# A change to a kernel

A Trainium2 kernel in raw Bass. Each change is traced through the code before it is run; then its result is given, and at the end why.

## The inputs

From the reference program:

~~~python
D_MODEL = 1024
BATCH = 1
SEQ = 512
DEPTH = 2
DN_HEADS = 8
DN_HEAD_DIM = 128
DN_WIDTH = DN_HEADS * DN_HEAD_DIM
DN_CONV = 4
DN_CHUNK = 64
SWA_Q_HEADS = 16
SWA_KV_HEADS = 2
SWA_HEAD_DIM = 64
SWA_GROUP = SWA_Q_HEADS // SWA_KV_HEADS
SWA_WIDTH = SWA_Q_HEADS * SWA_HEAD_DIM
SWA_KV_WIDTH = SWA_KV_HEADS * SWA_HEAD_DIM
WINDOW = 128
SWA_BLOCK = 128
ROPE_THETA = 500000.0
ROPE_DIM = SWA_HEAD_DIM // 4
D_FF = 2816
FFN_CONV = 3
EPS = 1e-6
IN_SIZES = (3 * DN_WIDTH, DN_WIDTH, DN_HEADS, DN_HEADS, SWA_WIDTH, SWA_KV_WIDTH, SWA_KV_WIDTH, D_MODEL, D_MODEL)
IN_TOTAL = 4 * DN_WIDTH + 2 * DN_HEADS + SWA_WIDTH + 2 * SWA_KV_WIDTH + 2 * D_MODEL
DEPTH_2 = 1
CHUNK = 64
LEFT_CHUNKS = 8
BAND_CHUNKS = LEFT_CHUNKS + 1
BAND = BAND_CHUNKS * CHUNK
N_HEADS = 8
HEAD_DIM = 64
ATTN_WIDTH = N_HEADS * HEAD_DIM
MAX_REL = 128
N_REL = CHUNK + MAX_REL
ATTN_SCALE = 1.0 / math.sqrt(HEAD_DIM)
NEG_INF = -1e30
SSM_WIDTH = 512
SSM_GROUP = 16
SSM_GROUPS = SSM_WIDTH // SSM_GROUP
def setup_inputs(seed=0):
    out = dict(first_inputs(seed))
    for name, value in second_inputs(seed + 1).items():
        if name != "x":
            out[name + "_2"] = value
    return out
def setup_inputs(seed=0):
    import zlib
    import numpy as np
    out = dict(_drawn_inputs(seed))
    spreads = {}
    factors = {'norm_mix': 4.42,
     'dn_norm': 6.836,
     'swa_q_norm': 8.0,
     'swa_k_norm': 8.0,
     'swa_sinks': 4.686,
     'norm_ffn': 2.903,
     'ffn_conv_b': 4.975,
     'norm_gain_2': 8.0,
     'rel_bias_2': 8.0,
     'ssm_a_re_2': 64.0,
     'ssm_a_im_2': 64.0,
     'ssm_log_dt_2': 64.0,
     'ssm_b_re_2': 64.0,
     'ssm_b_im_2': 64.0,
     'ssm_c_re_2': 64.0,
     'ssm_c_im_2': 64.0,
     'b_glu_2': 60.488,
     'gate_bias_2': 45.395,
     'final_gain_2': 7.925}
    for name, (base, spread) in spreads.items():
        noise = np.random.default_rng([zlib.crc32(name.encode()), seed]).standard_normal(out[name].shape)
        drawn = base * np.exp(spread * noise) if base else spread * noise
        out[name] = __import__('jax').numpy.asarray(drawn.astype(out[name].dtype))
    for name, factor in factors.items():
        out[name] = (out[name] * factor).astype(out[name].dtype)
    return out
~~~

## The kernel

This version passes the check below. Parts that the changes do not touch are left out, as marked.

~~~python
import math
from contextlib import ExitStack
import numpy as np
import concourse.bass as bass
from concourse import mybir
F32 = mybir.dt.float32
F32R = mybir.dt.float32r
I32 = mybir.dt.int32
ALU = mybir.AluOpType
ACT = mybir.ActivationFunctionType
AX_X = mybir.AxisListType.X
ds = bass.ds
P = 128
D, T, DEPTH = 1024, 512, 2
KD, TT = D // P, T // P
# ... lines 16 to 22 left out
GA_COL = SV_COL + 128
GB_COL = GA_COL + D
HD = 64
# ... lines 26 to 30 left out
NH2 = 8
N_REL = 192
NG, GC, NS = 32, 16, 64
ST = NG * NS // P
# ... lines 35 to 76 left out
    at, n = {}, 0
    for name, a in parts.items():
        at[name] = (n, a.shape[1])
        n += a.shape[1]
    return np.ascontiguousarray(np.concatenate([a.astype(np.float32) for a in parts.values()], 1)), at
ADA, TM, SW, QKV, SO, Z, DN, WO, UP, DOWN, SLABS = 0, 8, 9, 14, 26, 30, 34, 38, 42, 64, 76
N_ADA, N_REST = TM - ADA, 16
G_TM, G_SW, G_QKV, G_SO, G_GB, G_GA, G_Z, G_DN, G_WO, G_UP, G_DOWN = 0, 2, 12, 36, 44, 52, 60, 68, 76, 84, 128
RING = 2
BANKS = 4
DOWN_K = (8, 7, 7)
# ... lines 88 to 92 left out
    bank, use, used = {}, {}, [0] * BANKS
    for gt in range(G_DOWN + 8):
        bank[gt] = gt % 3 if G_QKV <= gt < G_SO or G_GB <= gt < G_Z else gt % BANKS
# ... lines 96 to 98 left out
def build(nc, d, out):
    _, where = constants()
    n_const = where[SECOND][0]
    with ExitStack() as ctx:
# ... lines 103 to 108 left out
        ident, ones = const("ident"), const("ones")
# ... lines 110 to 113 left out
        pv = sb("pv", [P, 3 * P])
# ... lines 115 to 126 left out
        hh, hl = (nc.alloc_sbuf_tensor_at(n, [P, KD, T], F32R, offset=after_arena + (8 + 8 * e) * 4 * T)
                  for e, n in enumerate(("hh", "hl")))
        SPLIT_SQ, SPLIT_WK, SPLIT_W = 32, 40, 52
        ps = [ctx.enter_context(nc.psum_tensor(f"ps{b}", [P, T], F32)) for b in range(8)]
        half_pi, eps = const("half_pi"), const("eps")
# ... lines 132 to 184 left out
            def gemm(pe, gt, rhs, nk=KD, i=0, per=0, weights=None, m=P, k0=0, k1=None, ready=None):
                k1 = nk if k1 is None else k1
                if k0 == 0:
                    pe.wait_ge(low_made, gt + 1 + i * per)
                    if use[gt] > 0:
                        pe.wait_ge(evacuated[bank[gt]], use[gt] + i * (per // BANKS))
                w_high, w_low = weights or halves(gt, nk)
                for k in range(k0, k1):
                    if ready is not None:
                        pe.wait_ge(ready, k + 1)
                    for w, r in ((w_high, rhs[0]), (w_high, rhs[1]), (w_low, rhs[0])):
                        ins = nc.tensor.matmul(ps[bank[gt]][0:m, :], w[:, k, :], r[:, k, :],
                                               start=(k == 0 and w is w_high and r is rhs[0]),
                                               stop=(k == nk - 1 and w is w_low))
                if k1 == nk:
                    ins.then_inc(part_made, 1)
# ... lines 201 to 205 left out
        def norm(sem, name, gains, shifts, whole=None):
# ... lines 207 to 249 left out
            def sem(name):
                s = st.enter_context(nc.semaphore(name))
                setup_sems.append(s.num)
                return s
# ... lines 254 to 314 left out
        with ExitStack() as st:
            layer_sems = []
            def sem(name):
                s = st.enter_context(nc.semaphore(name))
                layer_sems.append(s.num)
                return s
# ... lines 321 to 436 left out
            with nc.Fori(0, DEPTH) as l:
# ... lines 438 to 667 left out
                NU, LAG, QKV_TILES, SILU = 8, 3, 24, 4
# ... lines 669 to 766 left out
                        def after(u):
                            dve.wait_ge(a_exp, 3 * u + 3)
                            nc.vector.tensor_tensor(st_(u, 4), st_(u, 3), st_(u, 1), ALU.add).then_inc(a_mid, 1)
                            dve.wait_ge(a_mid, 2 * u + 1)
                            nc.vector.reciprocal(st_(u, 5), st_(u, 4)).then_inc(a_mid, 1)
                            dve.wait_ge(a_mid, 2 * u + 2)
                            for j in range(2):
                                half = s1(u)[:, width(u) * j:width(u) * (j + 1)]
                                ins = nc.vector.tensor_scalar(half, half, st_(u, 5)[:, j:j + 1], None, ALU.mult)
                            ins.then_inc(a_post, 1)
# ... lines 777 to 814 left out
                        def copies(u):
                            act.wait_ge(a_tp, u + 1)
                            if u >= 2:
                                act.wait_ge(a_out, u - 1)
                            nc.scalar.activation(turned(u)[:, 0:2 * width(u)], ps[6][:, 0:2 * width(u)], ACT.Copy).then_inc(a_tc, 1)
                        def store(w):
                            m, t, bank_ = stored(w)
                            act.wait_ge(a_out, 2 * w + 2)
                            nc.scalar.activation(o_swa[0][:, m, t], bank_, ACT.Copy).then_inc(a_high, 1)
# ... lines 824 to 952 left out
                NEG, KDS, GS = (small[:, 144 + 32 * n:176 + 32 * n] for n in range(3))
# ... lines 954 to 1568 left out
                with nc.Block() as block:
# ... lines 1570 to 1601 left out
                    def _(dve):
                        with dve.Fori(0, 2) as i:
                            for pair in range(2):
                                for e in range(2):
# ... lines 1606 to 1608 left out
                                    nc.vector.scalar_tensor_tensor(out=xs, in0=ps[bank[gt]][:, :].unsqueeze(1),
                                                                   scalar=mod[:, ds(40 + 4 * i + m, 1)], in1=xs,
                                                                   op0=ALU.mult, op1=ALU.add).then_inc(evacuated[bank[gt]], 1)
                nc.multi_engine_barrier(list(nc.engines), sems_to_clear=range(min(layer_sems), max(layer_sems) + 1))
        U2, Q2, K2, V2, ZA2, GA2, ZS2, GLU2, AO2, GS2, SO2, WO2, SLABS2 = 0, 2, 4, 6, 8, 10, 14, 16, 20, 24, 28, 32, 36
        T_U, T_Q, T_K, T_V, T_ZA, T_GA, T_ZS, T_GLU, T_AO, T_GS, T_SO, T_WO, TILES2 = (
            2 * n for n in (U2, Q2, K2, V2, ZA2, GA2, ZS2, GLU2, AO2, GS2, SO2, WO2, SLABS2))
# ... lines 1616 to 1622 stand in the diff
        with ExitStack() as st:
            def sem(name):
                return st.enter_context(nc.semaphore("b_" + name))
            landed = [sem(f"landed{s}") for s in range(RING)]
            high_made, low_made, part_made = sem("high_made"), sem("low_made"), sem("part_made")
            evacuated = [sem(f"evacuated{b}") for b in range(BANKS)]
            bank, use, used = gemm_banks_2()
            make_high, make_low, stage_high, stage_low, gemm, by_token = products(
# ... lines 1631 to 1637 left out
            def load_slab_2(sp, n):
                if n >= RING:
                    sp.wait_ge(low_made, 2 * (n - RING + 1))
                first = max(f for f in (U2, Q2, K2, V2, ZA2, GA2, ZS2, GLU2, AO2, GS2, SO2, WO2) if f <= n)
                if first in A_W:
                    src = cols2(d["w_in_2"], A_W[first] + 256 * (n - first))
                else:
                    w = {GLU2: "w_glu_2", AO2: "w_attn_out_2", SO2: "w_ssm_out_2", WO2: "w_out_2"}[first]
                    src = cols2(d[w], 256 * (n - first))
                sp.dma_start(slot(n, depth(n)), src).then_inc(landed[n % RING], 16)
# ... lines 1648 to 1650 left out
            def region(name, first, n, dt=F32):
                return nc.alloc_sbuf_tensor_at("b_" + name, [P, n, T], dt, offset=at_arena + first * 4 * T)
            def tile(a):
                return tiles[a][:, 0, :]
# ... lines 1655 to 1670 left out
            POWERS, CH = 9, 8
# ... lines 1672 to 1678 left out
            dt_row, dt_wide = tile(12)[0:16, P:P + 2], tile(12)[0:16, 2 * P:3 * P]
# ... lines 1680 to 1690 left out
            near_w = x_flat.rearrange("p (g m) -> p g m", g=NG)
            cos_n, sin_n, mag_n = (flat(m, 35 + 2 * n, ST * NCH).rearrange("p (s n) -> p s n", s=ST)
                                   for n, m in enumerate(("cos_n", "sin_n", "mag_n")))
            uc = flat("uc", 41, NG * NCH).rearrange("p (g n) -> p g n", g=NG)
            u_turn = region("u_turn", 45, 4)[:, :, :]
            w_c = [flat(f"w_c{n}", 45 + 2 * n, ST * NCH).rearrange("p (s n) -> p s n", s=ST) for n in range(2)]
# ... lines 1697 to 1699 left out
# ... lines 1700 to 1706 stand in the diff
            glu_at = (16, 17, 26, 49, 50, 51, 43, 44)
            ssm = region("ssm_high", 45, 4, F32R)[:, :, :], region("ssm_low", 27, 4, F32R)[:, :, :]
# ... lines 1709 to 1715 stand in the diff
                    ("rel_away", (NH2, 384)), ("bias_away", (P, 4, T)), ("u_away", (4, P, T)),
                    ("k_away", (NG * GC, N_K)), ("y_away", (4, P, T))))
            s_rows, s_b, s_c, s_rel, s_far, s_scr, s_tab, s_dtin, s_const, x_out, x_back = (
                sem("s_" + s) for s in ("rows", "b", "c", "rel", "far", "scr", "tab", "dtin", "const", "xout", "xback"))
            s_turned, s_vec, s_step, s_act, s_pad, s_ttr, s_wide, s_dt = (
                sem("s_" + s) for s in ("turned", "vec", "step", "act", "pad", "ttr", "wide", "dt"))
            n_squared, n_summed, n_rs, n_scaled, n_high, n_low = (
                sem("n_" + s) for s in ("squared", "summed", "rs", "scaled", "high", "low"))
            s_flip, s_bias, s_masked, bias_out, bias_in = (
                sem(s) for s in ("flip", "bias", "masked", "bias_out", "bias_in"))
# ... lines 1726 to 1733 stand in the diff
            g_gelu, g_high, g_low, a_times, a_high, a_low, ga_sig, zs_silu, g_mid, g_glu, o_high, o_low, ma_made = (
# ... lines 1735 to 1764 stand in the diff
                        at += n
                    sp.dma_start(rows2[at:at + 8, :], d["final_gain_2"].rearrange("(k p) -> k p", p=P)).then_inc(s_rows, 16)
                    for n, name in enumerate(("ssm_a_re_2", "ssm_a_im_2")):
                        sp.dma_start(rows2[VEC + 16 * n:VEC + 16 * n + 16, :],
                                     d[name].rearrange("a (s r) p -> (a s) (r p)", r=2)).then_inc(s_rows, 16)
# ... lines 1770 to 1772 left out
# ... lines 1773 to 1778 stand in the diff
# ... lines 1779 to 1826 left out
# ... lines 1827 to 1837 stand in the diff
                    for gt in range(TILES2):
# ... lines 1839 to 1849 stand in the diff
# ... lines 1850 to 1886 left out
                    def drive():
                        pe.wait_ge(uc_in, 16 * CH)
                        pe.wait_ge(e_kept, 8)
                        for hf in range(2):
                            for n in range(2):
                                for s in range(8 * hf, 8 * hf + 8):
                                    for r in range(2):
                                        ins = nc.tensor.matmul(
                                            ps[4 + 2 * n + hf][NS * r:NS * r + NS, (s % 8) * NCH:(s % 8 + 1) * NCH],
                                            drive_w[n][:, s, NS * r:NS * r + NS], uc[:, 2 * s + r, :], start=True, stop=True)
# ... lines 1897 to 1909 stand in the diff
                                        ins = nc.tensor.matmul(ps[4 + 2 * hf + r][:, c0 + 1:c0 + NCH],
                                                               read_w[n][rows_, s, 1:POWERS, :].rearrange("p j q -> p (j q)"),
# ... lines 1912 to 1917 stand in the diff
                    for gt in range(2, T_GA):
# ... lines 1919 to 1921 left out
                        if gt == T_U + 3:
                            pe.wait_ge(s_tab, 16)
                            pe.wait_ge(s_vec, 1)
                            pe.wait_ge(s_pad, 4)
                            pe.wait_ge(n_rs, 1)
# ... lines 1927 to 1933 stand in the diff
                        elif gt == T_K + 3:
                            drive()
# ... lines 1936 to 1979 stand in the diff
# ... lines 1980 to 1985 left out
                    for gt in range(T_SO, T_WO):
# ... lines 1987 to 2010 stand in the diff
                    exp_ln_tables()
                    for k in range(KD):
# ... lines 2013 to 2032 stand in the diff
                    act.wait_ge(s_act, 5)
                    nc.scalar.activation(COS, ABS, ACT.Sin, bias=half_pi, scale=-1.0).then_inc(s_act, 1)
# ... lines 2035 to 2038 left out
                    def keep_turned(gt):
                        act.wait_ge(v_turned, gt - T_V + 1)
                        c0 = P * (gt - T_V)
# ... lines 2042 to 2048 left out
                    for gt in range(T_GA):
# ... lines 2050 to 2086 left out
                        elif gt == T_ZA + 1:
                            for b in range(4):
                                act.wait_ge(z_y, b + 1)
                                nc.scalar.activation(uc.rearrange("p (s r) n -> p r s n", r=2)[:, b % 2, 8 * (b // 2):8 * (b // 2) + 8, :],
# ... lines 2091 to 2119 stand in the diff
                            if j == 0:
# ... lines 2121 to 2160 left out
                    for t in range(KD):
# ... lines 2162 to 2164 left out
                        act.wait_ge(l_added, t + 1)
                        if t >= 2:
# ... lines 2167 to 2179 stand in the diff
                    def step(ins):
# ... lines 2181 to 2192 left out
                    for n in range(2):
# ... lines 2194 to 2197 left out
                                                                 scalar=1.0 - 2.0 * n, in1=mask, op0=ALU.mult, op1=ALU.mult)
# ... lines 2199 to 2204 stand in the diff
                    step(nc.vector.tensor_scalar(MAG8, MAG, float(CH), None, ALU.mult))
                    step(nc.vector.tensor_scalar(TURNS, THETA, 1 / TWO_PI, ROUNDER, ALU.mult, ALU.add))
                    step(nc.vector.tensor_scalar(TURNS, TURNS, -ROUNDER, None, ALU.add))
                    for part in TURN:
# ... lines 2209 to 2223 stand in the diff
                    step(nc.vector.tensor_tensor(CYC8, CYC8, TURNS, ALU.subtract))
# ... lines 2225 to 2316 left out
                    for hf in range(2):
                        h8 = slice(8 * hf, 8 * hf + 8)
                        re, im = (ps[4 + 2 * n + hf][:, :].rearrange("p (s n) -> p s n", n=NCH) for n in range(2))
                        dve.wait_ge(z_drive, 2 * hf + 2)
                        dve.wait_ge(z_step, made[0])
                        for out_, t, b in ((0, cos_n, re), (1, sin_n, im), (2, cos_n, im), (3, sin_n, re)):
                            done = unrolled(nc.vector.tensor_tensor(prod[out_], t[:, h8, :], b, ALU.mult))
# ... lines 2324 to 2329 stand in the diff
                        whole_w = w_c[n].rearrange("p s n -> p (s n)")
                        done = unrolled(nc.vector.tensor_tensor_scan(whole_w, mag_n.rearrange("p s n -> p (s n)"), whole_w, 0.0,
                                                                     ALU.mult, ALU.add))
                    for hf in range(2):
# ... lines 2334 to 2337 left out
                        dve.wait_ge(z_step, done)
                        unrolled(nc.vector.tensor_tensor(w_c[0][:, h8, :], prod[0], prod[1], ALU.subtract))
                        done = unrolled(nc.vector.tensor_tensor(w_c[1][:, h8, :], prod[2], prod[3], ALU.add))
# ... lines 2341 to 2377 stand in the diff
                                nc.vector.tensor_tensor(y_split[1][:, a, :], y2[:, a, :], y_split[0][:, a, :], ALU.subtract
                                                        ).then_inc(g_low, 1)
# ... lines 2380 to 2386 stand in the diff
                        split_low(*attn, za, t, a_high, a_low)
# ... lines 2388 to 2416 left out
                    for t in range(KD):
                        gt = T_WO + t
                        dve.wait_ge(part_made, gt + 1)
# ... lines 2420 to 2429 stand in the diff
    from concourse import mybir as _mybir
    from concourse.bass_utils import run_bass_kernel_spmd as _run
    nc = _bacc.Bacc("TRN2", target_bir_lowering=False, num_devices=1)
    table, _ = constants()
# ... lines 2434 to 2442 left out
~~~

## The check

Each version is built for the chip and then run in the instruction-level simulator with its race detector on. The run must end, and the outputs must be finite and agree with the reference within bounds. A version can fail by a data race, a semaphore race, a deadlock, NaN or inf, wrong values, a read of memory that it has not written, or a refusal by the build. The simulator fills memory that was never written with NaN and refuses most reads of bytes that still belong to an earlier tile. The race detector takes semaphore waits and drains, with what follows from them, as order. Queue order serves between TensorE's matmuls and transposes, except in the row-tile case below; on another engine it does not order a compute instruction's write after an earlier compute instruction's read, whatever the distance. It also counts as data races, when nothing orders them, two engines on one PSUM bank and 32-partition quadrant, reads included; two matmuls from different row tiles of one tiling mode into one bank and quadrant; and two Pool instructions in which different Q7 cores both read or both write the same 16 partitions, the cores being counted from each operand's start partition. A wait on an engine's compute instruction covers its earlier compute instructions. Most reads of SBUF or PSUM bytes last written under another tensor's name are refused, padding included.

## Change 1, to the kernel above

~~~diff
--- before.py
+++ after.py
@@ -1616,7 +1616,7 @@
         def gemm_banks_2():
             bank, use, used = {}, {}, [0] * BANKS
             for gt in range(TILES2):
-                bank[gt] = gt % 3 if T_GA <= gt < T_GLU else gt % BANKS
+                bank[gt] = gt % 3 if T_GA <= gt < T_GLU or gt >= T_WO else gt % BANKS
                 use[gt] = used[bank[gt]]
                 used[bank[gt]] += 1
             return bank, use, used
@@ -1700,7 +1700,6 @@
             za, zs = region("za", 27, 4)[:, :, :], region("zs", 12, 4)[:, :, :]
             bias_home = region("bias_home", 31, 4)[:, :, :]
             bias_tab = bias_home.rearrange("p a (b k) -> p (a b) k", k=2 * P)
-            sc_at, tn_at = (16, 17, 49, 50), (26, 51)
             y_turn, y2 = region("y_turn", 22, 4)[:, :, :], region("y2", 45, 4)[:, :, :]
             y_split = region("y_high", 22, 4, F32R)[:, :, :], region("y_low", 18, 4, F32R)[:, :, :]
             attn = region("attn_high", 0, 4, F32R)[:, :, :], region("attn_low", 31, 4, F32R)[:, :, :]
@@ -1709,7 +1708,8 @@
             ma, gs = region("ma", 35, 8)[:, :, :], region("gs", 4, 8)[:, :, :]
             merged = region("merged_high", 18, 8, F32R)[:, :, :], region("merged_low", 35, 8, F32R)[:, :, :]
             ga = x
-            normed = region("normed", 0, 8)[:, :, :]
+            gained = region("gained", 0, 8)[:, :, :]
+            root_mean = lists[:, 300:304]
             rows_out = region("rows_out", 27, 8)[:, :, :].rearrange("p (t a) c -> p t (a c)", t=TT)
             rel_away, bias_away, u_away, k_away, y_away = (
                 nc.dram_tensor(name, shape, F32, kind="Internal").ap() for name, shape in (
@@ -1726,8 +1726,8 @@
             u_kept, u_out, uc_in, k_mm, k_kept, k_out, near_in = (
                 sem(s) for s in ("u_kept", "u_out", "uc_in", "k_mm", "k_kept", "k_out", "near_in"))
             read_made, drive_made, e_turned, e_kept = (sem(s) for s in ("read_made", "drive_made", "e_turned", "e_kept"))
-            z_ph, z_trig, z_drive, z_step, z_h, z_y, z_yc, y_out, y_in = (
-                sem("z_" + s) for s in ("ph", "trig", "drive", "step", "h", "y", "yc", "yout", "yin"))
+            z_ph, z_trig, z_drive, z_step, z_h, z_y, z_yc, y_out, y_in, z_taken = (
+                sem("z_" + s) for s in ("ph", "trig", "drive", "step", "h", "y", "yc", "yout", "yin", "taken"))
             v_kept, v_turned = sem("v_kept"), sem("v_turned")
             t_sc, t_pre, t_exp, t_mid, t_post, t_tp, t_tc, t_out, t_done = (
                 sem("t_" + s) for s in ("sc", "pre", "exp", "mid", "post", "tp", "tc", "out", "done"))
@@ -1735,30 +1735,28 @@
                 sem(s) for s in ("g_gelu", "g_high", "g_low", "a_times", "a_high", "a_low", "ga_sig", "zs_silu", "g_mid",
                                  "g_glu", "o_high", "o_low", "ma_made"))
             m_times, m_sum, m_high, m_low = (sem("m_" + s) for s in ("times", "sum", "high", "low"))
-            l_added, l_squared, l_summed, l_rs, l_scaled, l_turned, l_copied, l_stored = (
-                sem("l_" + s) for s in ("added", "squared", "summed", "rs", "scaled", "turned", "copied", "stored"))
-            units = [(b, n) for b in range(TT) for n in range(NH2)]
-            LAG2 = 3
-            at_pre, pre_total = {}, 0
-            for n, (b, _) in enumerate(units):
-                at_pre[n] = pre_total
-                pre_total += 3 + (b >= 2)
+            l_added, l_squared, l_summed, l_rs, l_gained, l_turned, l_left, l_right, l_stored = (
+                sem("l_" + s) for s in ("added", "squared", "summed", "rs", "gained", "turned", "left", "right", "stored"))
+            pairs2 = [(b, w) for b in range(TT) for w in range(NH2 // 2)]
+            LAG2 = 2
             GELU_AT = T_GA + 5
-            def st2(u, n):
-                return lists[:, 320 + 8 * (u % 4) + n:320 + 8 * (u % 4) + n + 1]
-            def score(u, a, b):
-                return tile(sc_at[u % 4])[:, a:b]
-            def turned2(u, a, b):
-                return tile(tn_at[u % 2])[:, a:b]
-            def value_bank(u):
-                return ps[7 if u // 2 % 2 else 3]
+            sc_home = [region(f"scores{e}", 35 + 2 * e, 2) for e in range(3)]
+            tn_home = [region(f"turned{e}", a, 2) for e, a in enumerate((16, 49))]
+            def width2(u):
+                return P * (pairs2[u][0] + 1)
+            def pre_of(u):
+                return sum(6 if b >= 2 else 4 for b, _ in pairs2[:u])
+            def st2(u, n, w=2):
+                return lists[:, 320 + 8 * (u % 4) + 2 * n:320 + 8 * (u % 4) + 2 * n + w]
+            def score(u, e, a, b):
+                return sc_home[u % 3][:, e, a:b]
+            def turned2(u, e, a, b):
+                return tn_home[u % 2][:, e, a:b]
             def steps_of(gt):
-                return range(3 * (gt - T_GA), 3 * (gt - T_GA) + 3)
+                return range(2 * (gt - T_GA), 2 * (gt - T_GA) + 2)
             with nc.Block() as block:
                 @block.sync
                 def _(sp):
-                    for n in range(RING):
-                        load_slab_2(sp, n)
                     at = 0
                     for name, n in (("norm_gain_2", 8), ("ssm_d_2", 4), ("b_glu_2", 8), ("gate_bias_2", 16)):
                         sp.dma_start(rows2[at:at + n, :], d[name].rearrange("a (k p) -> (a k) p", p=P)).then_inc(s_rows, 16)
@@ -1773,6 +1771,8 @@
                     for n, name in enumerate(("ssm_c_re_2", "ssm_c_im_2")):
                         sp.dma_start(c_raw[n].rearrange("p (a q) -> p a q", a=4),
                                      d[name].rearrange("l (a g) c p -> (g c) (l a) p", a=4)).then_inc(s_c, 16)
+                    for n in range(RING):
+                        load_slab_2(sp, n)
                     for n, name in enumerate(("ssm_b_re_2", "ssm_b_im_2")):
                         sp.dma_start(b_raw[n].rearrange("p (s c) -> p s c", c=GC),
                                      d[name].rearrange("a (s r) p c -> (r p) (a s) c", r=2)).then_inc(s_b, 16)
@@ -1827,11 +1827,11 @@
                     for n in range(27, SLABS2):
                         load_slab_2(sp, n)
                     sp.wait_ge(s_far, 16)
-                    for n in range(2 * TT):
-                        a, t = n // TT, n % TT
-                        sp.wait_ge(l_copied, n + 1)
-                        sp.dma_start(out[0, t * P:(t + 1) * P, a * T:(a + 1) * T], rows_out[:, t, a * T:(a + 1) * T]
-                                     ).then_inc(l_stored, 16)
+                    for t in range(TT):
+                        for a, copied in enumerate((l_left, l_right)):
+                            sp.wait_ge(copied, t + 1)
+                            sp.dma_start(out[0, t * P:(t + 1) * P, a * T:(a + 1) * T], rows_out[:, t, a * T:(a + 1) * T]
+                                         ).then_inc(l_stored, 16)
                     sp.wait_ge(l_stored, 16 * 2 * TT)
                 @block.gpsimd
                 def _(pool):
@@ -1839,11 +1839,12 @@
                         make_low(pool, nc.gpsimd, gt // 2, gt % 2, gt, depth(gt // 2))
                 @block.tensor
                 def _(pe):
-                    pe.wait_ge(s_rows, 16 * 7)
-                    nc.tensor.transpose(ps[4][:, 0:76], rows2[0:76, :], ident[0:76, 0:76])
-                    pe.wait_ge(s_dt, 1)
-                    nc.tensor.transpose(ps[4][:, 76:92], dt_wide, ident[0:16, 0:16]).then_inc(s_turned, 1)
                     for k in range(KD):
+                        if k == 6:
+                            pe.wait_ge(s_rows, 16 * 7)
+                            nc.tensor.transpose(ps[4][:, 0:76], rows2[0:76, :], ident[0:76, 0:76])
+                            pe.wait_ge(s_dt, 1)
+                            nc.tensor.transpose(ps[4][:, 76:92], dt_wide, ident[0:16, 0:16]).then_inc(s_turned, 1)
                         pe.wait_ge(n_squared, k + 1)
                         nc.tensor.matmul(ps[7][:, :], ones, tile(40 + k % 2), start=(k == 0), stop=(k == KD - 1)
                                          ).then_inc(n_summed, 1)
@@ -1897,13 +1898,15 @@
                                 ins.then_inc(z_drive, 1)
                     def read_out():
                         pe.wait_ge(near_in, 16 * CH)
-                        for hf in range(2):
+                        def near(hf):
+                            for s in range(8 * hf, 8 * hf + 8):
+                                for r in range(2):
+                                    nc.tensor.matmul(ps[4 + 2 * hf + r][:, (s % 8) * NCH:(s % 8 + 1) * NCH],
+                                                     near_w[:, 2 * s + r, :], uc[:, 2 * s + r, :], start=(s % 8 == 0), stop=False)
+                        def far_of(hf):
                             pe.wait_ge(z_h, hf + 1)
                             for s in range(8 * hf, 8 * hf + 8):
                                 c0 = (s % 8) * NCH
-                                for r in range(2):
-                                    nc.tensor.matmul(ps[4 + 2 * hf + r][:, c0:c0 + NCH], near_w[:, 2 * s + r, :],
-                                                     uc[:, 2 * s + r, :], start=True, stop=False)
                                 for n in range(2):
                                     for r in range(2):
                                         rows_ = slice(NS * r, NS * r + NS)
@@ -1912,6 +1915,11 @@
                                                                w_c[n][rows_, s, 0:NCH - 1], start=False, stop=(n == 1))
                                         if n == 1 and s % 8 == 7:
                                             ins.then_inc(z_y, 1)
+                        pe.wait_ge(z_taken, 2)
+                        near(0)
+                        near(1)
+                        far_of(0)
+                        far_of(1)
                     def values_by_token(gt):
                         pe.wait_ge(v_kept, gt - T_V + 1)
                         by_token(ps[bank[gt]], v_rows[gt % 2]).then_inc(v_turned, 1)
@@ -1927,7 +1935,7 @@
                             for a in range(4):
                                 nc.tensor.matmul(ps[4 + a][:, :], const2("flip"), flipped[:, a, :], start=True, stop=True
                                                  ).then_inc(s_flip, 1)
-                        elif gt == T_Q + 2:
+                        elif gt == T_Q + 3:
                             find_taps()
                         elif gt in (T_K, T_K + 2):
                             turn_drive((gt - T_K) // 2)
@@ -1936,44 +1944,47 @@
                         elif gt == T_V + 3:
                             read_out()
                     def scores(u):
-                        b, n = units[u]
-                        r, w = HD * (n % 2), P * (b + 1)
-                        if u >= 2:
-                            pe.wait_ge(t_pre, at_pre[u - 2] + 1 + (units[u - 2][0] >= 2))
-                        nc.tensor.matmul(ps[4 + u % 2][:, 0:w], q2[r:r + HD, n // 2, b * P:(b + 1) * P],
-                                         k2[r:r + HD, n // 2, 0:w], start=True, stop=True).then_inc(t_sc, 1)
+                        b, w = pairs2[u]
+                        if u >= 1:
+                            pe.wait_ge(t_pre, pre_of(u) - 2)
+                        for e in range(2):
+                            ins = nc.tensor.matmul(ps[4 + e][:, 0:width2(u)], q2[HD * e:HD * e + HD, w, b * P:(b + 1) * P],
+                                                   k2[HD * e:HD * e + HD, w, 0:width2(u)], start=True, stop=True)
+                            ins.then_inc(t_sc, 1)
                     def turn(u):
-                        pe.wait_ge(t_post, u + 1)
+                        pe.wait_ge(t_post, 2 * u + 2)
                         if u >= 1:
-                            pe.wait_ge(t_tc, u)
-                        for m in range(units[u][0] + 1):
-                            ins = nc.tensor.transpose(ps[6][:, m * P:(m + 1) * P], score(u, m * P, (m + 1) * P), ident)
-                        ins.then_inc(t_tp, 1)
+                            pe.wait_ge(t_tc, 2 * u)
+                        for e in range(2):
+                            for m in range(pairs2[u][0] + 1):
+                                ins = nc.tensor.transpose(ps[6 + e][:, m * P:(m + 1) * P], score(u, e, m * P, (m + 1) * P), ident)
+                            ins.then_inc(t_tp, 1)
                     def values(u):
-                        b, n = units[u]
-                        r = HD * (n % 2)
-                        pe.wait_ge(t_tc, u + 1)
-                        if n % 2 == 0 and u >= 4:
-                            pe.wait_ge(t_done, u // 2 - 1)
+                        b, w = pairs2[u]
+                        pe.wait_ge(t_tc, 2 * u + 2)
+                        if u >= 1:
+                            pe.wait_ge(t_done, u)
                         for m in range(b + 1):
-                            ins = nc.tensor.matmul(value_bank(u)[r:r + HD, 0:P], v2[:, m, n * HD:(n + 1) * HD],
-                                                   turned2(u, m * P, (m + 1) * P), start=(m == 0), stop=(m == b))
+                            for e in range(2):
+                                ins = nc.tensor.matmul(ps[3][HD * e:HD * e + HD, 0:P],
+                                                       v2[:, m, (2 * w + e) * HD:(2 * w + e + 1) * HD],
+                                                       turned2(u, e, m * P, (m + 1) * P), start=(m == 0), stop=(m == b))
                         ins.then_inc(t_out, 1)
                     def step(u):
-                        if u < len(units):
+                        if u < len(pairs2):
                             scores(u)
-                        if LAG2 <= u < len(units) + LAG2:
+                        if LAG2 <= u < len(pairs2) + LAG2:
                             turn(u - LAG2)
-                        if u >= LAG2 + 1:
+                        if LAG2 < u <= len(pairs2) + LAG2:
                             values(u - LAG2 - 1)
                     pe.wait_ge(z_yc, 4)
                     for b in range(BANKS):
                         pe.wait_ge(evacuated[b], use[T_GA - BANKS + b] + 1)
                     for gt in range(T_GA, T_GLU):
                         for j, u in enumerate(steps_of(gt)):
-                            gemm(pe, gt, (hh, hl), k0=3 * j, k1=min(3 * j + 3, KD))
+                            gemm(pe, gt, (hh, hl), k0=4 * j, k1=4 * j + 4)
                             step(u)
-                    pe.wait_ge(t_done, len(units) // 2)
+                    pe.wait_ge(t_done, len(pairs2))
                     pe.wait_ge(g_low, 4)
                     for gt in range(T_GLU, T_AO):
                         gemm(pe, gt, y_split, nk=4)
@@ -1987,24 +1998,32 @@
                         gemm(pe, gt, ssm, nk=4)
                     def total(k):
                         pe.wait_ge(l_squared, k + 1)
-                        nc.tensor.matmul(ps[7][:, :], ones, tile(43 + k % 2), start=(k == 0), stop=(k == KD - 1)
-                                         ).then_inc(l_summed, 1)
+                        for t in range(TT):
+                            ins = nc.tensor.matmul(ps[3][:, t:t + 1], tile(43 + k % 2)[:, t * P:(t + 1) * P], ones[:, 0:1],
+                                                   start=(k == 0 and t == 0), stop=(k == KD - 1))
+                        ins.then_inc(l_summed, 1)
+                    def turn_out(k, t, bank_):
+                        return nc.tensor.transpose(bank_[:, (k % 4) * P:(k % 4 + 1) * P], gained[:, k, t * P:(t + 1) * P], ident)
                     for t in range(KD):
                         gemm(pe, T_WO + t, merged, ready=m_low if t == 0 else None)
-                        if t >= 1:
+                        if t == 0:
+                            pe.wait_ge(evacuated[3], used[3])
+                        else:
                             total(t - 1)
+                        if 1 <= t <= 4:
+                            pe.wait_ge(l_gained, t)
+                            for n in range(TT):
+                                ins = turn_out(t - 1, n, ps[4 + n])
+                            ins.then_inc(l_turned, 1)
                     total(KD - 1)
-                    for n in range(2 * TT):
-                        a, t = n // TT, n % TT
-                        if n == 0:
-                            for b in range(BANKS):
-                                pe.wait_ge(evacuated[b], used[b])
-                        if n >= 4:
-                            pe.wait_ge(l_copied, n - 3)
-                        pe.wait_ge(l_scaled, 4 * a + 4)
-                        for k in range(4):
-                            ins = nc.tensor.transpose(ps[n % 4][:, k * P:(k + 1) * P], normed[:, 4 * a + k, t * P:(t + 1) * P],
-                                                      ident)
+                    for n in range(TT):
+                        if n < 3:
+                            pe.wait_ge(evacuated[n], used[n])
+                        else:
+                            pe.wait_ge(l_rs, 2)
+                        pe.wait_ge(l_gained, KD)
+                        for k in range(4, KD):
+                            ins = turn_out(k, n, ps[n])
                         ins.then_inc(l_turned, 1)
                 @block.scalar
                 def _(act):
@@ -2013,20 +2032,20 @@
                         if k >= 2:
                             act.wait_ge(n_summed, k - 1)
                         nc.scalar.activation(tile(40 + k % 2), x[:, k, :], ACT.Square).then_inc(n_squared, 1)
+                    act.wait_ge(n_summed, KD)
+                    nc.scalar.activation(tile(42), ps[7][:, :], ACT.Ln, bias=eps, scale=1 / D).then_inc(n_rs, 1)
+                    act.wait_ge(n_rs, 1)
+                    nc.scalar.activation(tile(43), tile(42), ACT.Exp, scale=-0.5).then_inc(n_rs, 1)
                     act.wait_ge(s_vec, 1)
                     nc.scalar.activation(DT, LDT, ACT.Exp).then_inc(s_act, 1)
                     high(act, 0)
                     high(act, 1)
-                    act.wait_ge(n_summed, KD)
-                    nc.scalar.activation(tile(42), ps[7][:, :], ACT.Ln, bias=eps, scale=1 / D).then_inc(n_rs, 1)
-                    act.wait_ge(n_rs, 1)
-                    nc.scalar.activation(tile(43), tile(42), ACT.Exp, scale=-0.5).then_inc(n_rs, 1)
+                    for k in range(KD):
+                        act.wait_ge(n_scaled, k + 1)
+                        nc.scalar.activation(hh[:, k, :], tile(44 + k), ACT.Copy).then_inc(n_high, 1)
                     act.wait_ge(s_step, 3)
                     nc.scalar.activation(MAG, MAG, ACT.Exp).then_inc(s_act, 1)
                     nc.scalar.activation(MAG8, MAG8, ACT.Exp).then_inc(s_act, 1)
-                    for k in range(KD):
-                        act.wait_ge(n_scaled, k + 1)
-                        nc.scalar.activation(hh[:, k, :], tile(44 + k), ACT.Copy).then_inc(n_high, 1)
                     act.wait_ge(s_step, 9)
                     nc.scalar.activation(SIN, THETA, ACT.Sin).then_inc(s_act, 1)
                     nc.scalar.activation(ABS, THETA, ACT.Abs).then_inc(s_act, 1)
@@ -2091,29 +2110,28 @@
                                                      ps[4 + b][:, :].rearrange("p (s n) -> p s n", s=8), ACT.Copy
                                                      ).then_inc(z_yc, 1)
                     def exps(u):
-                        b, n = units[u]
-                        w = P * (b + 1)
-                        act.wait_ge(t_pre, at_pre[u] + 3 + (b >= 2))
-                        nc.scalar.activation(score(u, 0, w), score(u, 0, w), ACT.Exp, bias=st2(u, 1),
-                                             accum_out=st2(u, 2)).then_inc(t_exp, 1)
+                        act.wait_ge(t_pre, pre_of(u + 1))
+                        for e in range(2):
+                            part = score(u, e, 0, width2(u))
+                            nc.scalar.activation(part, part, ACT.Exp, bias=st2(u, 1)[:, e:e + 1],
+                                                 accum_out=st2(u, 2)[:, e:e + 1]).then_inc(t_exp, 1)
                     def copies(u):
-                        w = P * (units[u][0] + 1)
-                        act.wait_ge(t_tp, u + 1)
                         if u >= 2:
                             act.wait_ge(t_out, u - 1)
-                        nc.scalar.activation(turned2(u, 0, w), ps[6][:, 0:w], ACT.Copy).then_inc(t_tc, 1)
-                    def store(pair):
-                        b, n = units[2 * pair]
-                        act.wait_ge(t_out, 2 * pair + 2)
-                        nc.scalar.activation(q2[:, n // 2, b * P:(b + 1) * P], value_bank(2 * pair)[:, 0:P], ACT.Copy
-                                             ).then_inc(t_done, 1)
+                        for e in range(2):
+                            act.wait_ge(t_tp, 2 * u + e + 1)
+                            nc.scalar.activation(turned2(u, e, 0, width2(u)), ps[6 + e][:, 0:width2(u)], ACT.Copy).then_inc(t_tc, 1)
+                    def store(u):
+                        b, w = pairs2[u]
+                        act.wait_ge(t_out, u + 1)
+                        nc.scalar.activation(q2[:, w, b * P:(b + 1) * P], ps[3][:, 0:P], ACT.Copy).then_inc(t_done, 1)
                     def step(u):
-                        if u < len(units):
+                        if LAG2 <= u < len(pairs2) + LAG2:
+                            copies(u - LAG2)
+                        if u < len(pairs2):
                             exps(u)
-                        if LAG2 <= u < len(units) + LAG2:
-                            copies(u - LAG2)
-                        if u >= LAG2 + 1 and (u - LAG2 - 1) % 2 == 1:
-                            store((u - LAG2 - 1) // 2)
+                        if LAG2 < u <= len(pairs2) + LAG2:
+                            store(u - LAG2 - 1)
                     for gt in range(T_GA, T_GLU):
                         for j, u in enumerate(steps_of(gt)):
                             step(u)
@@ -2167,13 +2185,14 @@
                             act.wait_ge(l_summed, t - 1)
                         nc.scalar.activation(tile(43 + t % 2), x[:, t, :], ACT.Square).then_inc(l_squared, 1)
                     act.wait_ge(l_summed, KD)
-                    nc.scalar.activation(tile(49), ps[7][:, :], ACT.Ln, bias=eps, scale=1 / D).then_inc(l_rs, 1)
+                    nc.scalar.activation(root_mean, ps[3][:, 0:TT], ACT.Ln, bias=eps, scale=1 / D).then_inc(l_rs, 1)
                     act.wait_ge(l_rs, 1)
-                    nc.scalar.activation(tile(49), tile(49), ACT.Exp, scale=-0.5).then_inc(l_rs, 1)
-                    for n in range(2 * TT):
-                        a, t = n // TT, n % TT
-                        act.wait_ge(l_turned, n + 1)
-                        nc.scalar.activation(rows_out[:, t, a * T:(a + 1) * T], ps[n % 4][:, :], ACT.Copy).then_inc(l_copied, 1)
+                    nc.scalar.activation(root_mean, root_mean, ACT.Exp, scale=-0.5).then_inc(l_rs, 1)
+                    act.wait_ge(l_turned, 4)
+                    act.wait_ge(l_rs, 2)
+                    for t in range(TT):
+                        nc.scalar.activation(rows_out[:, t, 0:T], ps[4 + t][:, :], ACT.Copy, scale=root_mean[:, t:t + 1]
+                                             ).then_inc(l_left, 1)
                 @block.vector
                 def _(dve):
                     steps = [0]
@@ -2199,6 +2218,15 @@
                         ins.then_inc(s_pad, 1)
                     dve.wait_ge(s_turned, 1)
                     nc.vector.tensor_copy(pv[:, 0:92], ps[4][:, 0:92]).then_inc(s_vec, 1)
+                    dve.wait_ge(n_rs, 2)
+                    for k in range(KD + 2):
+                        if k < KD:
+                            nc.vector.scalar_tensor_tensor(out=tile(44 + k), in0=x[:, k, :], scalar=pv[:, k:k + 1],
+                                                           in1=tile(43), op0=ALU.mult, op1=ALU.mult).then_inc(n_scaled, 1)
+                        if k >= 2:
+                            dve.wait_ge(n_high, k - 1)
+                            nc.vector.tensor_tensor(hl[:, k - 2, :], tile(42 + k), hh[:, k - 2, :], ALU.subtract
+                                                    ).then_inc(n_low, 1)
                     dve.wait_ge(s_act, 1)
                     step(nc.vector.tensor_tensor(THETA, A_IM, DT, ALU.mult))
                     step(nc.vector.tensor_tensor(MAG, A_RE, DT, ALU.mult))
@@ -2209,15 +2237,6 @@
                         step(nc.vector.scalar_tensor_tensor(out=THETA, in0=TURNS, scalar=-part, in1=THETA,
                                                             op0=ALU.mult, op1=ALU.add))
                     step(nc.vector.tensor_scalar(THETA, THETA, PI_SAFE, -PI_SAFE, ALU.min, ALU.max))
-                    dve.wait_ge(n_rs, 2)
-                    for k in range(KD + 2):
-                        if k < KD:
-                            nc.vector.scalar_tensor_tensor(out=tile(44 + k), in0=x[:, k, :], scalar=pv[:, k:k + 1],
-                                                           in1=tile(43), op0=ALU.mult, op1=ALU.mult).then_inc(n_scaled, 1)
-                        if k >= 2:
-                            dve.wait_ge(n_high, k - 1)
-                            nc.vector.tensor_tensor(hl[:, k - 2, :], tile(42 + k), hh[:, k - 2, :], ALU.subtract
-                                                    ).then_inc(n_low, 1)
                     step(nc.vector.tensor_scalar(CYC, THETA, 1 / TWO_PI, None, ALU.mult))
                     step(nc.vector.tensor_scalar(CYC8, CYC, float(CH), None, ALU.mult))
                     step(nc.vector.tensor_scalar(TURNS, CYC8, ROUNDER, -ROUNDER, ALU.add, ALU.add))
@@ -2324,6 +2343,7 @@
                         dve.wait_ge(z_step, done - 2)
                         unrolled(nc.vector.tensor_tensor(w_c[0][:, h8, :], prod[0], prod[1], ALU.add))
                         dve.wait_ge(z_step, done)
+                        nc.vector.sem_inc(z_taken, 1)
                         unrolled(nc.vector.tensor_tensor(w_c[1][:, h8, :], prod[2], prod[3], ALU.subtract))
                     dve.wait_ge(z_step, made[0])
                     for n in range(2):
@@ -2341,37 +2361,38 @@
                         dve.wait_ge(z_step, done)
                         nc.vector.sem_inc(z_h, 1)
                     def before(u):
-                        b, n = units[u]
-                        w, near = P * (b + 1), P * max(b - 1, 0)
-                        at = at_pre[u]
-                        dve.wait_ge(t_sc, u + 1)
-                        if u >= 4:
-                            dve.wait_ge(t_tp, u - 3)
-                        if b >= 2:
-                            nc.vector.tensor_scalar(score(u, 0, near), ps[4 + u % 2][:, 0:near], HD ** -0.5, far[:, n:n + 1],
-                                                    ALU.mult, ALU.add).then_inc(t_pre, 1)
-                            at += 1
-                        nc.vector.scalar_tensor_tensor(out=score(u, near, w), in0=ps[4 + u % 2][:, near:w], scalar=HD ** -0.5,
-                                                       in1=bias_tab[:, n, 2 * P - (w - near):2 * P], op0=ALU.mult, op1=ALU.add
-                                                       ).then_inc(t_pre, 1)
-                        dve.wait_ge(t_pre, at + 1)
-                        nc.vector.tensor_reduce(st2(u, 0), score(u, 0, w), AX_X, ALU.max).then_inc(t_pre, 1)
-                        dve.wait_ge(t_pre, at + 2)
+                        b, w = pairs2[u]
+                        whole_w, near = width2(u), P * max(b - 1, 0)
+                        if u >= 3:
+                            dve.wait_ge(t_tp, 2 * u - 4)
+                        for e in range(2):
+                            dve.wait_ge(t_sc, 2 * u + e + 1)
+                            if b >= 2:
+                                nc.vector.tensor_scalar(score(u, e, 0, near), ps[4 + e][:, 0:near], HD ** -0.5,
+                                                        far[:, 2 * w + e:2 * w + e + 1], ALU.mult, ALU.add).then_inc(t_pre, 1)
+                            nc.vector.scalar_tensor_tensor(
+                                out=score(u, e, near, whole_w), in0=ps[4 + e][:, near:whole_w], scalar=HD ** -0.5,
+                                in1=bias_tab[:, 2 * w + e, 2 * P - (whole_w - near):2 * P], op0=ALU.mult, op1=ALU.add
+                                ).then_inc(t_pre, 1)
+                        dve.wait_ge(t_pre, pre_of(u + 1) - 2)
+                        nc.vector.tensor_reduce(st2(u, 0), sc_home[u % 3][:, :, 0:whole_w], AX_X, ALU.max).then_inc(t_pre, 1)
+                        dve.wait_ge(t_pre, pre_of(u + 1) - 1)
                         nc.vector.tensor_scalar(st2(u, 1), st2(u, 0), -1.0, None, ALU.mult).then_inc(t_pre, 1)
                     def after(u):
-                        w = P * (units[u][0] + 1)
-                        dve.wait_ge(t_exp, u + 1)
+                        dve.wait_ge(t_exp, 2 * u + 2)
                         nc.vector.reciprocal(st2(u, 3), st2(u, 2)).then_inc(t_mid, 1)
                         dve.wait_ge(t_mid, u + 1)
-                        nc.vector.tensor_scalar(score(u, 0, w), score(u, 0, w), st2(u, 3), None, ALU.mult).then_inc(t_post, 1)
+                        for e in range(2):
+                            part = score(u, e, 0, width2(u))
+                            nc.vector.tensor_scalar(part, part, st2(u, 3)[:, e:e + 1], None, ALU.mult).then_inc(t_post, 1)
                     dve.wait_ge(bias_in, 16)
                     dve.wait_ge(s_far, 16)
                     for gt in range(T_GA, T_GLU):
                         for u in steps_of(gt):
-                            if u < len(units):
+                            if 1 <= u < len(pairs2) + 1:
+                                after(u - 1)
+                            if u < len(pairs2):
                                 before(u)
-                            if 1 <= u < len(units) + 1:
-                                after(u - 1)
                         if gt == GELU_AT + 1:
                             for a in range(4):
                                 dve.wait_ge(g_high, a + 1)
@@ -2380,7 +2401,7 @@
                     def split_low(high, low, whole, t, made, done):
                         dve.wait_ge(made, t + 1)
                         nc.vector.tensor_tensor(low[:, t, :], whole[:, t, :], high[:, t, :], ALU.subtract).then_inc(done, 1)
-                    dve.wait_ge(t_done, len(units) // 2)
+                    dve.wait_ge(t_done, len(pairs2))
                     for t in range(4):
                         nc.vector.tensor_tensor(za[:, t, :], za[:, t, :], q2[:, t, :], ALU.mult).then_inc(a_times, 1)
                     for t in range(4):
@@ -2420,10 +2441,13 @@
                         nc.vector.tensor_tensor(x[:, t, :], x[:, t, :], ps[bank[gt]][:, :], ALU.add).then_inc(l_added, 1)
                         dve.wait_ge(l_added, t + 1)
                         nc.vector.sem_inc(evacuated[bank[gt]], 1)
+                        nc.vector.tensor_scalar(gained[:, t, :], x[:, t, :], pv[:, 36 + t:37 + t], None, ALU.mult
+                                                ).then_inc(l_gained, 1)
                     dve.wait_ge(l_rs, 2)
-                    for k in range(KD):
-                        nc.vector.scalar_tensor_tensor(out=normed[:, k, :], in0=x[:, k, :], scalar=pv[:, 36 + k:37 + k],
-                                                       in1=tile(49), op0=ALU.mult, op1=ALU.mult).then_inc(l_scaled, 1)
+                    for t in range(TT):
+                        dve.wait_ge(l_turned, 4 + t + 1)
+                        nc.vector.tensor_scalar(rows_out[:, t, T:2 * T], ps[t][:, :], root_mean[:, t:t + 1], None, ALU.mult
+                                                ).then_inc(l_right, 1)
 def kernel(**inputs):
     import numpy as _np
     import concourse.bacc as _bacc
~~~

### Trace

1. Hunks in order.
- `gemm_banks_2`: tiles `gt >= T_WO` use `gt % 3`.
- `sc_at`/`tn_at` go; `normed` becomes `gained` (region 0..7); `root_mean = lists[:, 300:304]`.
- `z_taken` is added; `l_scaled` and `l_copied` give way to `l_gained`, `l_left`, `l_right`.
- Attention works on 16 pairs, with `sc_home` on tiles 35..40 and `tn_home` on 16,17 and 49,50.
- SP: the first slab loads move after the `c_raw` loads; the output loop goes by `t`.
- PE: the `rows2` and `dt_wide` transposes move to `k == 6`; `read_out` splits into near and far; `find_taps` moves to `T_Q + 3`; pair functions; `total` goes to `ps[3]`; output transposes are reordered.
- ACT: the `n_rs` pair moves ahead of `act.wait_ge(s_vec, 1)`; hh copies move earlier; pair functions; output copies are scaled.
- DVE: the normalising loop moves directly after the `pv` copy; `sem_inc(z_taken)`; pair functions; `gained` and the right half of the output.

2. Banks. T_WO = 64, so tiles 64..71 take banks 1,2,0,1,2,0,1,2. Bank 3 is last used by tile 63. `total(0)` follows `pe.wait_ge(evacuated[3], used[3])`. It starts once, at k = 0 and t = 0, which clears the bits of bank 3. Columns 1..3 then overwrite at k = 0, and all four columns add for k >= 1. No gemm touches bank 3 in that span. By the banks and the `start` flag the sums are sound.

3. Output tail. `gained[t]` is written after `l_added >= t + 1`. Its tiles 4..7 overlap `gs`, but the write follows `part_made` of tile 64, whose gemm waited for all eight `m_low`. `l_turned` gets four increments in the WO loop (k = 0..3 into ps4..7) and four after it; DVE waits for 5..8 and ACT for 4, all from PE in order. The transposes into ps3 wait for `l_rs >= 2`, so the Ln read of ps3 is over. `rows_out` per t is 1024 wide, and SP waits on each half. `root_mean` is waited for on both engines. Apart from `st2`, the other views of `lists` are left out.

4. Pair counts. `pre_of` gives 4 per pair for b < 2, else 6. For u = 0: scores raise `t_sc` to 2, the two bias ops raise `t_pre` to 2, the max raises it to 3, the negation to 4, and exps waits for 4. For u = 9 (b = 2, w = 1): `pre_of(9)` = 32 + 6 = 38, and scores wait for 36, which covers pair 8's PSUM reads. For u = 15, the last `values` runs at step 18; 12 tiles give 24 steps. The score slot u % 3 is guarded by `t_tp >= 2u - 4`, the turns of pairs up to u-3. `turned2` slot u % 2 is guarded by `t_out >= u - 1`.

5. Could PE, ACT and DVE lock each other? At step u, PE scores(u) needs before(u-1), turn(u-2) needs after(u-2), and values(u-3) needs copies(u-3) and store(u-4) from ACT step u-1. ACT copies(u-2) needs the turn at PE step u, and store(u-3) needs `values(u-3)` from the same step. DVE after(u-1) needs exps(u-1). Each arrow points to earlier work.

6. Banks in attention: the two scores use ps4 and ps5 from different row tiles, so their banks differ. The values of e = 0 and e = 1 share ps3 on different quadrants with full K, as column tiles. Tiles 35..40 held `cos_n`, `sin_n` and `mag_n`; their last reads precede `z_h`, and the chain `z_h`, `z_y`, `z_yc`, `t_sc` leads to the first score write.

7. Near/far. `near` waits for `z_taken >= 2`, each increment issued after `dve.wait_ge(z_step, done)` covering the four product reads. `start=(s % 8 == 0)` clears a whole bank once; later columns find clear bits and overwrite; far adds onto set bits. The ACT rewrite of `uc` waits for `z_y`, later than all near reads.

8. Moved PE transposes. ACT's square 7 needs `n_summed >= 6`, which PE supplies for k = 0..5 before stopping at k = 6. ps4 and ps7 are separate banks. `s_turned` then leads DVE to copy `pv`. No cycle is visible.

9. Now the moved DVE loop. The neighbours are: `nc.vector.tensor_copy(pv[:, 0:92], ps[4][:, 0:92]).then_inc(s_vec, 1)`, then `dve.wait_ge(n_rs, 2)`, then `scalar_tensor_tensor(out=tile(44 + k), in0=x[:, k, :], scalar=pv[:, k:k + 1], ...)`. The second compute instruction reads a [P,1] scalar that the first writes. Does any wait between them cover the copy?

10. Before the change, `dve.wait_ge(s_act, 1)` stood between them. ACT raised `s_act` with DT's Exp after `act.wait_ge(s_vec, 1)`, so the wait carried the completion of the copy. That wait now stands after the loop, in front of THETA.

11. Does `n_rs >= 2` carry it instead? In the new order, ACT runs the squares, `act.wait_ge(n_summed, KD)`, Ln, `act.wait_ge(n_rs, 1)`, Exp, and only afterwards `act.wait_ge(s_vec, 1)`. `n_summed` comes from PE, which in this loop waits on `s_rows`, `s_dt` and `n_squared`; its wait on `s_vec` is at `T_U + 3`, later. PE's `s_turned` is an input of the copy and not its completion. So neither `n_rs` increment depends on the copy.

12. Can queue order close it? The Trainium skill's VectorE page says the DRAIN does not make a same-engine read-after-write safe, and that a [P,1] value used as the next op's scalar is read stale without a semaphore. The intervening wait is on an unrelated event, possibly long since met, and is neither a DVE compute op nor a drain. For k = 0 the read of `pv[:, 0:1]` is unordered with the write of `pv[:, 0:92]`. For k = 2, `dve.wait_ge(n_high, 1)` comes after that trip's STT, and ACT's `n_high` follows its `s_vec` wait, so only from k = 3 are the reads ordered. The reads of k = 0, 1, 2 stay open.

13. `find_taps` one tile later: its waits and consumers are left out; the printed gemm waits do not close a cycle. Slab loads moved on SP carry no wait for n < 2.

14. Weighing: attention closes, and so do the waits of the tail and near/far. The `pv` write against the `pv[:, k:k+1]` reads on VectorE has no semaphore path, and this holds on every schedule. The forecast is a data race at the start of the second part; stale values would be its effect, but the detector should report the race first.

Verdict before the run: it fails with a data race (chance of passing: 8 in 100).

### Result

The version failed with a data race.

~~~text
RaceCondition: Single-core race (core 0)
READ(pv) without proper synchronization with prior op WRITE(pv) which is DVE instruction #2319, but this READ is only synchronized with DVE instructions through #2314.
Prior Instruction I-13045 : DVE TensorCopy wait:S[b_s_turned]>=1 out=[dt.float32@pv_set:[[384, 128], [1, 92]]] in=[dt.float32@ps4_set:[[512, 128], [1, 92]]]  update:S[b_s_vec]++1
Current Instruction I-13047 : DVE TensorScalarPtr wait:S[b_n_rs]>=2 out=[dt.float32@b_tile44_9793_set:[[512, 128], [1, 512]]] in=[dt.float32@x_53_set:[[4096, 128], [1, 512]], dt.float32@pv_set:[[384, 128], [1, 1]], dt.float32@b_tile43_9792_set:[[512, 128], [1, 512]]] op0=AluOpType.mult reverse0=False op1=AluOpType.mult reverse1=False apply_transpose=False is_tensor_scalar_addr=False is_scalar_tensor_tensor=True is_tensor_tensor_scan=False negate_second_output=False  update:S[b_n_scaled]++1
~~~

## Why change 1 failed

Another version passed the same check. Against the failing version:

~~~diff
--- before.py
+++ after.py
@@ -1912,7 +1912,8 @@
                                         rows_ = slice(NS * r, NS * r + NS)
                                         ins = nc.tensor.matmul(ps[4 + 2 * hf + r][:, c0 + 1:c0 + NCH],
                                                                read_w[n][rows_, s, 1:POWERS, :].rearrange("p j q -> p (j q)"),
-                                                               w_c[n][rows_, s, 0:NCH - 1], start=False, stop=(n == 1))
+                                                               w_c[n][rows_, s, 0:NCH - 1], start=False,
+                                                               stop=(n == 1 and s % 8 == 7))
                                         if n == 1 and s % 8 == 7:
                                             ins.then_inc(z_y, 1)
                         pe.wait_ge(z_taken, 2)
@@ -2000,7 +2001,7 @@
                         pe.wait_ge(l_squared, k + 1)
                         for t in range(TT):
                             ins = nc.tensor.matmul(ps[3][:, t:t + 1], tile(43 + k % 2)[:, t * P:(t + 1) * P], ones[:, 0:1],
-                                                   start=(k == 0 and t == 0), stop=(k == KD - 1))
+                                                   start=(k == 0 and t == 0), stop=(k == KD - 1 and t == TT - 1))
                         ins.then_inc(l_summed, 1)
                     def turn_out(k, t, bank_):
                         return nc.tensor.transpose(bank_[:, (k % 4) * P:(k % 4 + 1) * P], gained[:, k, t * P:(t + 1) * P], ident)
@@ -2218,6 +2219,7 @@
                         ins.then_inc(s_pad, 1)
                     dve.wait_ge(s_turned, 1)
                     nc.vector.tensor_copy(pv[:, 0:92], ps[4][:, 0:92]).then_inc(s_vec, 1)
+                    dve.wait_ge(s_vec, 1)
                     dve.wait_ge(n_rs, 2)
                     for k in range(KD + 2):
                         if k < KD:
~~~

The message names the pair. I-13045 is `nc.vector.tensor_copy(pv[:, 0:92], ps[4][:, 0:92]).then_inc(s_vec, 1)`. I-13047 is the k = 0 `scalar_tensor_tensor`, whose per-partition scalar is `pv[:, k:k + 1]`. The change moved the normalising loop directly behind the copy, ahead of `dve.wait_ge(s_act, 1)`.

In the passing kernel that wait protected the read: ACT raised `s_act` by DT's Exp only after `act.wait_ge(s_vec, 1)`. The wait left in front, `dve.wait_ge(n_rs, 2)`, does not help. ACT now issues Ln and Exp before its `s_vec` wait, and PE's `n_summed` matmuls depend on `n_squared` and the copy's inputs, never on its completion. So the read was ordered with DVE only through #2314, while the copy is #2319.

The deciding rule stands in the VectorE page (the DRAIN does not make a same-engine read-after-write safe) and in the message.

The repair adds `dve.wait_ge(s_vec, 1)`, which waits on the copy's own completion; that cures the reported race. The passing version also narrows `stop` in `far_of` and in `total` to the last matmul of the bank. Neither line touches `pv`, and whether the failing version would pass with the wait alone was not run.

On a chip, that page measured a stale [P,1] scalar for two consecutive DVE ops with no semaphore. Here it would need `n_rs` to be met already when DVE arrives. The earlier DVE work is partly left out, so harm is possible but not settled (not run).

The trace in hindsight. Steps 9 to 12 decided it: they found the `pv` pair, the lost `s_act` cover and the absence of any path through `n_rs`. The message confirms exactly the k = 0 pair. The recount agrees: `pre_of(9)` = 32 + 6 = 38, and 12 tiles give 24 steps with the last `values` at step 18. Tiles 64 to 71 take banks 1,2,0,1,2,0,1,2. The reads of k = 0, 1, 2 are the open ones; the message names only k = 0. The pass of the other version fits the closure for attention under this checker. For near/far and the output tail it fits the waits and the `start` flags, but that version changed the `stop` flags there, so the failing version's `stop` flags remain untested. Step 13 and the `lists` remark in step 3 rested on left-out lines.

To carry over. When a block on VectorE moves up past a wait, trace whether that wait also carried, through another engine, the completion of an earlier VectorE write which the block reads, here as a [P,1] scalar.
